# Encoder layer with gated recurrence, local attention, convolution, feed-forward and embedding gate

A Trainium2 kernel in Tile, and a series of changes to it. Each change is traced through the code, then its result is given.

The kernel streams one packed weight array through the `raw` ring and splits weights and activations into `hi` and `lo` F32R parts, so that TensorE forms near-fp32 products in PSUM. `prod_a`, `prod_t` and `prod_h` run the matrix products; `prod_h` handles the groups named in `xs` with `seven`, which replaces eight block products by seven and collects some of them in extra banks `y`. Generators in `side` are advanced one yield per `step()`, so that transposes, recurrence and attention are emitted between the weight units. SBUF pools `cst`, `wp`, `big` and `ev`, and `late` once `p1` is released, stay open beside the phase pools, and after that release all eight PSUM banks form one ring with tag `bank`. Tile derives every semaphore from the order in which the code emits reads and writes, and a tile waits for a slot of its tag at its first write.

## The inputs

The reference program's inputs, by name, type and shape:

~~~text
x: float32 [1, 256, 2048]
p: float32 [1, 1, 256, 256]
w_in: float32 [1, 2048, 16384]
conv_w: float32 [1, 3, 1024]
hg_lb_logits: float32 [1, 1024]
hg_norm_g: float32 [1, 128]
att_rel_bias: float32 [1, 8, 513]
w_branch: float32 [1, 3, 1024, 2048]
w_o: float32 [1, 2048, 2048]
w_ff1: float32 [1, 2048, 8192]
w_ff2: float32 [1, 8192, 2048]
w_ple_in: float32 [1, 256, 2048]
w_ple_gate: float32 [1, 2048, 2048]
g_mix: float32 [1, 2048]
g_ff: float32 [1, 2048]
g_ple: float32 [1, 2048]
g_final: float32 [2048]
~~~

## The kernel

This version passes the check below.

~~~python
from contextlib import ExitStack
import concourse.bass as bass
import concourse.tile as tile
from concourse import mybir
from concourse._compat import with_exitstack
F32 = mybir.dt.float32
F32R = mybir.dt.float32r
U32 = mybir.dt.uint32
AF = mybir.ActivationFunctionType
ALU = mybir.AluOpType
AX = mybir.AxisListType
P = 128
T = 256
D = 2048
NK = D // P
CW = 1024
DFF = 8192
PLE = 256
EPS = 1e-6
LB_FLOOR = 1e-30
MASK = -1e30
MAX_REL = 256
GH = 4
NFG = 4
FT = DFF // P // NFG
WARM = 8
NORM_AT = 5
NC = D // 512
TURN_AT = 2
HALF = D // 2
GATES = ((1, "hg"), (2, "at"), (0, "cv"))
SEVEN = (1, 2, 4, 6)
SEVEN_FF = (2, 4)
C_CB, C_CC, C_CH, C_HQ, C_HF, C_HI, C_HG, C_AQ, C_AK, C_AV = [1024 * i for i in range(10)]
C_GA, C_GB, C_GC = 10240, 12288, 14336
def units():
    def tile_a(name, row, col, n):
        return [("a", name, row + 1024 * j, col) for j in range(n)]
    def tile_b(name, col, row=0, n=8):
        return [("b", name, row + 256 * j, col) for j in range(n)]
    def half_b(name, col, row=0, n=8, seven=()):
        for g in range(n):
            r = row + 256 * g
            if g in seven:
                yield "c", name, (r, col), (r, col + 512)
                yield "c", name, (r + P, col + 512), (r + P, col)
            else:
                yield "b", name, r, col
                yield "b", name, r, col + 512
    out = []
    for g in range(2):
        out += tile_b("w_in", C_HI + 512 * g)
        for h in range(4 * g, 4 * g + 4):
            for c in (C_HQ, C_HF, C_HG):
                out += tile_a("w_in", 0, c + P * h, 2)
        for h in range(4 * g, 4 * g + 4):
            for c in (C_AQ, C_AK):
                out += tile_a("w_in", 0, c + P * h, 2)
        out += tile_b("w_in", C_AV + 512 * g)
    for h in range(2):
        out += half_b("w_branch", HALF * h, GATES[0][0] * CW, 4)
    for j, _ in GATES:
        for h in range(2):
            out += half_b("w_in", (C_GA, C_GB, C_GC)[j] + HALF * h, seven=SEVEN)
            if j == GATES[0][0]:
                for i in range(4 * h, 4 * h + 4):
                    for c in (C_CC, C_CH, C_CB):
                        out += tile_a("w_in", 0, c + P * i, 2)
            else:
                out += half_b("w_branch", HALF * h, j * CW, 4)
    for c in range(NC):
        out += tile_b("w_o", 512 * c)
    for c in range(NC):
        out += tile_b("w_ple_in", 512 * c, 0, 1)
    for f in range(NFG):
        for h in range(2):
            out += half_b("w_ff1", f * 2048 + HALF * h, seven=SEVEN_FF)
        for h in range(2):
            out += half_b("w_ff2", HALF * h, f * 2048, seven=SEVEN_FF)
    for c in range(NC):
        out += tile_b("w_ple_gate", 512 * c)
    return out
@with_exitstack
def encoder_kernel(ctx: ExitStack, tc: tile.TileContext, xT, xtok, pT, wst, gains, gfin, convw, lblog,
                   normg, relb, out):
    nc = tc.nc
    V, S, G, PE = nc.vector, nc.scalar, nc.gpsimd, nc.tensor
    cst = ctx.enter_context(tc.tile_pool(name="cst", bufs=1))
    wp = ctx.enter_context(tc.tile_pool(name="wp", bufs=5))
    big = ctx.enter_context(tc.tile_pool(name="big", bufs=1))
    ev = ctx.enter_context(tc.tile_pool(name="ev", bufs=7))
    PS = bass.MemoryType.PSUM
    acc = tc.alloc_tile_pool(name="acc", bufs=4, space=PS, reuse_waits="tile")
    bgp = tc.alloc_tile_pool(name="bgp", bufs=2, space=PS, reuse_waits="tile")
    class Banks:
        def __init__(self, pool, name):
            self.pool, self.name = pool, name
        def tile(self, shape, dtype, name):
            return self.pool.tile(shape, dtype, name=self.name, tag="bank")
    def tt(out_, a, b, op):
        V.tensor_tensor(out_, a, b, op=op)
    gn = cst.tile([P, 3, NK], F32, name="gn")
    zeros = cst.tile([P, P], F32, name="zeros")
    V.memset(zeros, 0.0)
    wz = bgp.tile([P, 512], F32, name="bg")
    for _ in range(WARM):
        PE.matmul(wz[:, 0:P], zeros, zeros, start=True, stop=True)
    warm = cst.tile([P, 2], F32, name="warm")
    V.memset(warm, 1.0)
    S.activation(warm[:, 0:1], warm[:, 1:2], AF.Copy)
    g_mix, g_ff, g_ple = (gn[:, j, :] for j in range(3))
    xr = big.tile([P, NK, T], F32, name="xr", tag="b16", bufs=2)
    class Stream:
        def __init__(self):
            self.n = 0
            self.raw = None
        def whole(self):
            assert self.n % 2 == 0 and self.n >= 8
            raw = wp.tile([P, 2, 1024], F32, name="raw", bufs=3)
            nc.sync.dma_start(raw, wst[self.n // 2].rearrange("p (a b) -> p a b", a=2))
            self.n += 2
            return raw.rearrange("p a b -> p (a b)")
        def unit(self, hi=None, lo=None, adds=False):
            r, half = divmod(self.n, 2)
            if half == 0:
                self.raw = wp.tile([P, 2, 1024], F32, name="raw", bufs=3)
                if r == 0:
                    for k in range(4):
                        a, b = divmod(k, 2)
                        w = slice(512 * b, 512 * b + 512)
                        nc.sync.dma_start(self.raw[:, a, w], wst[0, :, 512 * k:512 * k + 512])
                        if k == 0:
                            nc.sync.dma_start(gn, gains)
                        load_x(k, 1)
                elif r < 4:
                    for j in range(2):
                        load_x(4 * r + 2 * j, 2)
                        nc.sync.dma_start(self.raw[:, j, :], wst[r, :, 1024 * j:1024 * j + 1024])
                else:
                    nc.sync.dma_start(self.raw, wst[r].rearrange("p (a b) -> p a b", a=2))
            self.n += 1
            raw = self.raw[:, half, :]
            if hi is None:
                hi = wp.tile([P, 1024], F32R, name="hi")
            if lo is None:
                lo = wp.tile([P, 1024], F32R, name="lo")
            if adds:
                assert r >= 4
                S.activation(lo, raw, AF.Copy, scale=-1.0)
                G.dma_start(lo, raw, accum_op=ALU.add)
                S.activation(hi, raw, AF.Copy)
                return hi, lo
            m = 2 if r < 4 else 1
            for j in range(m):
                w = slice(1024 // m * j, 1024 // m * (j + 1))
                if r < 4:
                    k = 4 * r + 2 * half + j
                    split(XN[:, k, :], xr[:, k, :], g_mix[:, k:k + 1])
                S.activation(hi[:, w], raw[:, w], AF.Copy)
                tt(lo[:, w], raw[:, w], hi[:, w].bitcast(F32), ALU.subtract)
            return hi, lo
    XN = big.tile([P, NK, 512], F32R, name="XN", tag="b32")
    def load_x(k, n):
        nc.sync.dma_start(xr[:, k:k + n, :], xT[:, k:k + n, :])
    def split(dst, src, gain=None):
        if gain is None:
            S.activation(dst[:, 0:T], src, AF.Copy)
            tt(dst[:, T:2 * T], src, dst[:, 0:T].bitcast(F32), ALU.subtract)
        else:
            S.activation(dst[:, 0:T], src, AF.Copy, scale=gain)
            V.scalar_tensor_tensor(dst[:, T:2 * T], src, gain, dst[:, 0:T].bitcast(F32),
                                   op0=ALU.mult, op1=ALU.subtract)
    def wide(name="wide"):
        return ev.tile([P, 512], F32, name=name, tag="w2")
    def narrow(name):
        return wide(name)[:, 0:T]
    stream = Stream()
    nxt = stream.unit
    def mm_a(ps, unit, x, k0, nk=8, first=False, last=False, w0=0):
        hi, lo = unit
        for j in range(nk):
            w = slice(w0 + P * j, w0 + P * j + P)
            k = k0 + j
            PE.matmul(ps, hi[:, w], x[:, k, :], start=first and j == 0, stop=False,
                      skip_group_check=True)
            PE.matmul(ps[:, 0:T], lo[:, w], x[:, k, 0:T], start=False, stop=last and j == nk - 1,
                      skip_group_check=True)
    def joined(ps):
        t = narrow("t")
        S.activation(t, ps[:, T:2 * T], AF.Copy)
        s = narrow("s")
        tt(s, ps[:, 0:T], t, ALU.add)
        return s
    def prod_a(x, n=2):
        ps = acc.tile([P, 512], F32, name="ps")
        for j in range(n):
            mm_a(ps, nxt(), x, 8 * j, first=j == 0, last=j == n - 1)
            if j < n - 1:
                step()
        return joined(ps)
    side = []
    def step():
        for it in side[:]:
            if next(it, StopIteration) is StopIteration:
                side.remove(it)
    def mm_b(ps, unit, x, k0, t, first=False, last=False):
        hi, lo = unit
        for j in range(2):
            k = k0 + j
            w = slice(512 * j, 512 * j + 512)
            xh, xl = block(x, k, t)
            PE.matmul(ps, xh, hi[:, w], start=first and j == 0, stop=False)
            PE.matmul(ps, xh, lo[:, w], start=False, stop=False)
            PE.matmul(ps, xl, hi[:, w], start=False, stop=last and j == 1)
    def prod_t(x, n=8):
        ps = [acc.tile([P, 512], F32, name="ps") for _ in range(2)]
        for u in range(n):
            unit = nxt()
            for t in range(2):
                mm_b(ps[t], unit, x, 2 * u, t, first=u == 0, last=u == n - 1)
            step()
        return ps
    def mm3(ps, x, w, first=False, last=False):
        PE.matmul(ps, x[0], w[0], start=first, stop=False)
        PE.matmul(ps, x[0], w[1], start=False, stop=False)
        PE.matmul(ps, x[1], w[0], start=False, stop=last)
    def block(x, k, t):
        if isinstance(x, list):
            x, k = x[k // 8], k % 8
        return x[:, k, P * t:P * t + P], x[:, k, T + P * t:T + P * t + P]
    def split_w(w, n):
        hi = wp.tile([P, 1024], F32R, name="hi")
        lo = wp.tile([P, 1024], F32R, name="lo")
        S.activation(hi[:, 0:n], w, AF.Copy)
        tt(lo[:, 0:n], w, hi[:, 0:n].bitcast(F32), ALU.subtract)
        return [(hi[:, a:a + 512], lo[:, a:a + 512]) for a in range(0, n, 512)]
    def seven(c, y, x, k, xs, first, last):
        raw = stream.whole()
        b11, = split_w(raw[:, 0:512], 512)
        mm3(y[0], block(x, k, 0), b11, first, last)
        t13 = twp.tile([P, 1024], F32, name="tw", bufs=2)
        tt(t13, raw[:, 512:1536], raw[:, 0:1024], ALU.subtract)
        b22, b21 = split_w(raw[:, 1024:2048], 1024)
        mm3(c[1], (xs[:, 3, :], xs[:, 7, :]), b22)
        mm3(c[0], block(x, k + 1, 0), b21)
        t24 = twp.tile([P, 1024], F32, name="tw", bufs=2)
        tt(t24[:, 0:512], raw[:, 1024:1536], t13[:, 0:512], ALU.subtract)
        tt(t24[:, 512:1024], raw[:, 1536:2048], t24[:, 0:512], ALU.subtract)
        t1, t3 = split_w(t13, 1024)
        mm3(y[1], (xs[:, 0, :], xs[:, 4, :]), t1, first, last)
        mm3(y[3], (xs[:, 2, :], xs[:, 6, :]), t3, first, last)
        t2, t4 = split_w(t24, 1024)
        mm3(y[2], (xs[:, 1, :], xs[:, 5, :]), t2, first, last)
        mm3(c[2], block(x, k + 1, 1), t4)
    def forms(xs, a):
        f = ev.tile([P, 4, P], F32, name="f", tag="w2")
        tt(f[:, 0, :], a[:, 0, P:T], a[:, 1, P:T], ALU.add)
        tt(f[:, 1, :], f[:, 0, :], a[:, 0, 0:P], ALU.subtract)
        tt(f[:, 2, :], a[:, 0, 0:P], a[:, 0, P:T], ALU.subtract)
        tt(f[:, 3, :], a[:, 1, 0:P], f[:, 1, :], ALU.subtract)
        S.activation(xs[:, 0:4, :], f, AF.Copy)
        tt(xs[:, 4:8, :], f, xs[:, 0:4, :].bitcast(F32), ALU.subtract)
    def prod_h(x, n=8, xs={}, adds=False, into=None):
        c = [acc.tile([P, 512], F32, name="ps") for _ in range(4)]
        y = o = None
        for g in range(n):
            if g in xs:
                if y is None:
                    y = [acc.tile([P, 512], F32, name="ps") for _ in range(4)]
                seven(c, y, x, 2 * g, xs[g], g == min(xs), g == max(xs))
                step()
                continue
            for h in range(2):
                unit = nxt(adds=adds and h == 0)
                for t in range(2):
                    mm_b(c[2 * t + h], unit, x, 2 * g, t, first=g == 0, last=g == n - 1)
                step()
            if xs and g > max(xs) and o is None:
                o = [wide("o") for _ in range(4)]
                S.activation(o[0], y[0], AF.Copy)
                tt(o[1], y[2], o[0], ALU.add)
                tt(o[2], y[3], o[1], ALU.add)
                tt(o[1], y[1], o[1], ALU.add)
                tt(o[3], y[1], o[2], ALU.add)
                if into:
                    for i in range(4):
                        tt(into[i], into[i], o[i], ALU.add)
                    o = into
        if not xs:
            return c
        for i in range(4):
            tt(o[i], c[i], o[i], ALU.add)
        return o
    def prod_b(x, dst):
        ps = prod_t(x)
        def evacuate():
            yield
            yield
            for t in range(2):
                S.activation(dst[:, t, :], ps[t], AF.Copy, scale=rcol[:, t:t + 1])
        side.append(evacuate())
    def turn(src, c, put, at=TURN_AT):
        for _ in range(at):
            yield
        for q in range(2):
            pt = bgp.tile([P, 2, T], F32, name="bg")
            for b in range(2):
                for t in range(2):
                    PE.transpose(pt[:, b, P * t:P * t + P],
                                 src[t][:, P * (2 * q + b):P * (2 * q + b) + P], ident)
            put(4 * c + 2 * q, pt)
    ident = cst.tile([P, P], F32, name="ident")
    ones_d = cst.tile([P, P], F32, name="ones_d")
    mask1 = cst.tile([P, 64], F32, name="mask1")
    masks = {H: cst.tile([P, 3, 32 // H], F32, name=f"mask{H}") for H in (2, 8, 32)}
    epst = cst.tile([P, 1], F32, name="epst")
    G.memset(ones_d, 1.0 / D)
    G.memset(epst, EPS)
    G.memset(ident, 1.0)
    G.affine_select(out=ident, in_=ident, compare_op=ALU.is_equal, fill=0.0, base=0,
                    pattern=[[-1, P]], channel_multiplier=1)
    def block_mask(m, step, lo, n):
        count = m.shape[1]
        G.memset(m, 1.0)
        G.affine_select(out=m, in_=m, compare_op=ALU.is_ge, fill=0.0, base=-lo,
                        pattern=[[-step, count]], channel_multiplier=1)
        G.affine_select(out=m, in_=m, compare_op=ALU.is_ge, fill=0.0, base=lo + n - 1,
                        pattern=[[step, count]], channel_multiplier=-1)
    block_mask(mask1, 2, 0, 1)
    for H, m in masks.items():
        for j in range(3):
            block_mask(m[:, j, :], 4 * H, j * H, H)
    rstd = cst.tile([P, T], F32, name="rstd")
    rcol = cst.tile([P, 2], F32, name="rcol")
    def norm1():
        for _ in range(NORM_AT):
            yield
        a = p1.tile([P, 4, T], F32, name="sq4", tag="aq")
        S.activation(a, xr[:, 0:4, :], AF.Square)
        for r in range(1, 4):
            yield
            b = p1.tile([P, 4, T], F32, name="sq4", tag=("ak", "av")[r % 2])
            S.activation(b, xr[:, 4 * r:4 * r + 4, :], AF.Square)
            tt(a, a, b, ALU.add)
        tt(a[:, 0:2], a[:, 0:2], a[:, 2:4], ALU.add)
        tt(a[:, 0], a[:, 0], a[:, 1], ALU.add)
        S.activation(rstd, mean_square(a[:, 0]), AF.Sqrt, bias=epst)
        V.reciprocal(rstd, rstd)
        yield
        pc = bgp.tile([P, 512], F32, name="bg")
        for t in range(2):
            PE.matmul(pc[:, t:t + 1], rstd[:, P * t:P * t + P], ones_d[:, 0:1], start=True, stop=True)
        S.activation(rcol, pc[:, 0:2], AF.Copy, scale=float(D // P))
    def mean_square(ss):
        pr = bgp.tile([P, 512], F32, name="bg")
        PE.matmul(pr[:, 0:T], ones_d, ss, start=True, stop=True)
        return pr[:, 0:T]
    yhg = big.tile([P, 8, 512], F32R, name="yhg", tag="b16", bufs=2)
    yat = big.tile([P, 8, 512], F32R, name="yat", tag="b16", bufs=2)
    p1 = tc.alloc_tile_pool(name="p1", bufs=1, reuse_waits="tile")
    def scaled(dst):
        tt(dst, prod_a(XN), rstd, ALU.mult)
        step()
    cw = cst.tile([P, 3, 8], F32, name="cw")
    lbl = cst.tile([P, 8], F32, name="lbl")
    ng = cst.tile([P, 1], F32, name="ng")
    lb = cst.tile([P, 8], F32, name="lb")
    le = cst.tile([P, 8], F32, name="le")
    lr = cst.tile([P, 8], F32, name="lr")
    lbf = cst.tile([P, 8], F32, name="lbf")
    oml = cst.tile([P, 8], F32, name="oml")
    def small_inputs():
        nc.sync.dma_start(cw, convw)
        nc.sync.dma_start(lbl, lblog)
        nc.sync.dma_start(ng, normg)
        tt(lb, lbl, lbl, ALU.subtract)
        S.activation(le, lb, AF.Exp)
        V.reciprocal(lr, le)
        tt(le, le, lr, ALU.mult)
        tt(lb, le, le, ALU.subtract)
        V.tensor_scalar(lbf, lb, LB_FLOOR, None, op0=ALU.max)
        V.tensor_scalar(oml, lb, -1.0, 1.0, op0=ALU.mult, op1=ALU.add)
    def hgrn(g, W, q, f, k, sg, v):
        n8 = 2 * GH
        AT = p1.tile([P, n8, P], F32, name="AT")
        X = p1.tile([P, GH, P], F32, name="X")
        G.memset(AT, 0.0)
        qa, ka, fa = (a.rearrange("p h t -> p (h t)") for a in (q, k, f))
        Wt = W.rearrange("p (h t) c -> p h t c", t=2)
        def scores(t):
            pl = bgp.tile([P, GH, T], F32, name="pl", bufs=1)
            for h in range(GH):
                PE.matmul(pl[:, h, 0:192], k[:, h, P * t:P * t + P], W[:, 2 * h + t, :],
                          start=True, stop=True)
            return pl, AT[:, GH * t:GH * t + GH, :]
        q2, k2, f2 = (a.rearrange("p (n two) -> p n two", two=2) for a in (qa, ka, fa))
        tt(q.rearrange("p h (t c) -> p h t c", t=2), Wt[:, :, :, 0:P],
           f.rearrange("p h (t c) -> p h t c", t=2), ALU.mult)
        S.activation(W[:, :, P:192], q2[:, :, 1].rearrange("p (c n) -> p c n", n=64), AF.Copy)
        yield
        yield
        id_b = ident.bitcast(U32)[:, None, :].to_broadcast([P, GH, P])
        m_b = mask1.bitcast(U32)[:, None, :].to_broadcast([P, GH, 64])
        for t in range(2):
            pl, at = scores(t)
            V.copy_predicated(at, id_b, pl[:, :, 0:P])
            V.copy_predicated(at.rearrange("p h (n two) -> p h n two", two=2)[:, :, :, 1], m_b,
                              pl[:, :, P:192])
            if t == 0:
                yield
        tt(q2[:, :, 1], q2[:, :, 1], f2[:, :, 0], ALU.mult)
        tt(k2[:, :, 0], k2[:, :, 0], f2[:, :, 1], ALU.mult)
        tot = p1.tile([P, GH * T // 2], F32, name="tot2")
        tt(tot, f2[:, :, 0], f2[:, :, 1], ALU.mult)
        for H in (2, 8, 32):
            n, nb = GH * T // (4 * H), 32 // H
            q4, k4 = (a.rearrange("p (n j i) -> p n j i", j=4, i=H) for a in (qa, ka))
            W6 = W.rearrange("p c (b j i) -> p (c b) j i", j=6, i=H)
            t4 = tot.rearrange("p (n j) -> p n j", j=4)
            def over(a, m):
                return a.to_broadcast([P, a.shape[1], m, H])
            S.activation(W6[:, :, 0:2, :], q4[:, :, 1:3, :], AF.Copy)
            S.activation(W6[:, :, 3, :], q4[:, :, 3, :], AF.Copy)
            tt(W6[:, :, 2::3, :], q4[:, :, 2:4, :], over(t4[:, :, 1:3, None], 2), ALU.mult)
            tt(W6[:, :, 4, :], W6[:, :, 5, :], t4[:, :, 1:2].to_broadcast([P, n, H]), ALU.mult)
            if H < 32:
                u = p1.tile([P, n, 2], F32, name=f"u{H}")
                nt = p1.tile([P, n], F32, name=f"tot{4 * H}")
                tt(u[:, :, 1], t4[:, :, 2], t4[:, :, 3], ALU.mult)
                tt(u[:, :, 0], t4[:, :, 1], u[:, :, 1], ALU.mult)
                tt(nt, t4[:, :, 0], u[:, :, 0], ALU.mult)
            else:
                u = p1.tile([P, n, 2], F32, name=f"u{H}")
                tt(u[:, :, 1], t4[:, :, 2], t4[:, :, 3], ALU.mult)
                tt(u[:, :, 0], t4[:, :, 1], u[:, :, 1], ALU.mult)
            yield
            yield
            mk = masks[H].bitcast(U32)
            for t in range(2):
                pl, at = scores(t)
                a4 = at.rearrange("p h (b j i) -> p h b j i", j=4, i=H)
                p6 = pl[:, :, 0:192].rearrange("p h (b j i) -> p h b j i", j=6, i=H)
                for j, (tq, sk) in enumerate(((1, 0), (2, 1), (2, 0), (3, 2), (3, 0), (3, 1))):
                    m = mk[:, sk, None, :, None].to_broadcast([P, GH, nb, H])
                    V.copy_predicated(a4[:, :, :, tq, :], m, p6[:, :, :, j, :])
                if t == 0:
                    yield
            ks = slice(0, n, 2) if H == 32 else slice(0, n)
            qs = slice(1, n, 2) if H == 32 else slice(0, n)
            tt(q4[:, qs, 1:4, :], W6[:, qs, 0:5:2, :], over(t4[:, qs, 0:1, None], 3), ALU.mult)
            tt(k4[:, ks, 2, :], k4[:, ks, 2, :],
               t4[:, ks, 3:4].to_broadcast([P, k4[:, ks].shape[1], H]), ALU.mult)
            tt(k4[:, ks, 0:2, :], k4[:, ks, 0:2, :], over(u[:, ks, :, None], 2), ALU.mult)
            if H < 32:
                tot = nt
        yield
        pl = bgp.tile([P, GH, P], F32, name="bg")
        for h in range(GH):
            PE.matmul(pl[:, h, :], k[:, h, 0:P], q[:, h, P:T], start=True, stop=True)
        S.activation(X, pl, AF.Copy)
        yield
        yield
        os = p1.tile([P, 2, GH, P], F32, name="os", tag="W")
        ms = p1.tile([P, 2, GH], F32, name="ms")
        for t in range(2):
            po = bgp.tile([P, GH, P], F32, name="bg")
            for h in range(GH):
                v0, v1 = (v[:, u, P * h:P * h + P] for u in range(2))
                if t:
                    PE.matmul(po[:, h, :], X[:, h, :], v0, start=True, stop=False)
                    PE.matmul(po[:, h, :], AT[:, GH + h, :], v1, start=False, stop=True)
                else:
                    PE.matmul(po[:, h, :], AT[:, h, :], v0, start=True, stop=True)
            for h in range(GH):
                S.activation(os[:, t, h, :], po[:, h, :], AF.Square, accum_out=ms[:, t, h:h + 1])
            S.activation(ms[:, t, :], ms[:, t, :], AF.Sqrt, scale=1.0 / P, bias=epst)
            V.reciprocal(ms[:, t, :], ms[:, t, :])
            for h in range(GH):
                S.activation(os[:, t, h, :], po[:, h, :], AF.Copy, scale=ms[:, t, h:h + 1])
            yield
        for t in range(2):
            c = slice(P * t, P * t + P)
            pt = bgp.tile([P, GH, P], F32, name="bg")
            for h in range(GH):
                PE.transpose(pt[:, h, :], os[:, t, h, :], ident)
            y = k[:, :, c]
            V.scalar_tensor_tensor(y, pt, ng, sg[:, :, c], op0=ALU.mult, op1=ALU.mult)
            hi = yhg[:, GH * g:GH * g + GH, c]
            S.activation(hi, y, AF.Copy)
            tt(yhg[:, GH * g:GH * g + GH, T + P * t:T + P * t + P], y, hi.bitcast(F32),
               ALU.subtract)
            yield
    def attention(h, q, k, sT):
        yield
        scale = P ** -0.5
        bias = p1.tile([P, T], F32, name="bias", bufs=2)
        nc.sync.dma_start(bias, relb[h])
        G.memset(bias[0:64, 192:256], MASK)
        ps = bgp.tile([P, 512], F32, name="bg")
        PE.matmul(ps[:, 0:P], q[:, 0:P], k[:, 0:P], start=True, stop=True)
        PE.matmul(ps[:, P:384], q[:, P:T], k, start=True, stop=True)
        s = p1.tile([P, 384], F32, name="s_at", bufs=2)
        V.scalar_tensor_tensor(s[:, 0:P], ps[:, 0:P], scale, bias[:, P:T], op0=ALU.mult,
                               op1=ALU.add)
        V.scalar_tensor_tensor(s[:, P:384], ps[:, P:384], scale, bias, op0=ALU.mult,
                               op1=ALU.add)
        st = p1.tile([P, 8], F32, name="st", bufs=2)
        for i, (a, b) in enumerate(((0, P), (P, 384))):
            V.tensor_reduce(st[:, i:i + 1], s[:, a:b], axis=AX.X, op=ALU.max, negate=True)
            S.activation(s[:, a:b], s[:, a:b], AF.Exp, bias=st[:, i:i + 1],
                         accum_out=st[:, 2 + i:3 + i])
        V.reciprocal(st[:, 4:6], st[:, 2:4])
        for i, (a, b) in enumerate(((0, P), (P, 384))):
            S.activation(s[:, a:b], s[:, a:b], AF.Copy, scale=st[:, 4 + i:5 + i])
        yield
        yield
        yield
        pt = bgp.tile([P, 512], F32, name="bg")
        for i in range(3):
            PE.transpose(pt[:, P * i:P * i + P], s[:, P * i:P * i + P], ident)
        S.activation(sT, pt[:, 0:384], AF.Copy)
    side.append(norm1())
    for g in range(2):
        hv = p1.tile([P, 2, 512], F32, name="hv")
        hq = p1.tile([P, GH, T], F32, name="hq")
        hw = p1.tile([P, 2 * GH, 192], F32, name="W")
        hf = p1.tile([P, GH, T], F32, name="hf")
        hk = p1.tile([P, GH, T], F32, name="hk")
        hs = p1.tile([P, GH, T], F32, name="hs")
        prod_b(XN, hv)
        if g == 0:
            small_inputs()
        for j in range(GH):
            h = GH * g + j
            tt(hw[:, 2 * j:2 * j + 2, 0:P], prod_a(XN).rearrange("p (t c) -> p t c", t=2),
               rstd.rearrange("p (t c) -> p t c", t=2), ALU.mult)
            step()
            z = narrow("z")
            scaled(z)
            S.activation(hf[:, j, :], z, AF.Sigmoid)
            V.tensor_scalar(hf[:, j, :], hf[:, j, :], oml[:, h:h + 1], lbf[:, h:h + 1],
                            op0=ALU.mult, op1=ALU.add)
            S.activation(hk[:, j, :], z, AF.Sigmoid, scale=-1.0)
            V.tensor_scalar(hk[:, j, :], hk[:, j, :], oml[:, h:h + 1], None, op0=ALU.mult)
            z = narrow("z")
            scaled(z)
            S.activation(hs[:, j, :], z, AF.Sigmoid)
            tt(hs[:, j, :], hs[:, j, :], z, ALU.mult)
        side.append(hgrn(g, hw, hq, hf, hk, hs, hv))
        av = p1.tile([P, 2, 512], F32, name="av")
        aq = p1.tile([P, GH, T], F32, name="aq")
        ak = p1.tile([P, GH, T], F32, name="ak")
        aw = p1.tile([P, GH, 384], F32, name="aw")
        for j in range(GH):
            scaled(aq[:, j, :])
            scaled(ak[:, j, :])
            side.append(attention(GH * g + j, aq[:, j, :], ak[:, j, :], aw[:, j, :]))
        prod_b(XN, av)
        while side:
            step()
        for j in range(GH):
            po = bgp.tile([P, 512], F32, name="bg")
            v0, v1 = (av[:, t, P * j:P * j + P] for t in range(2))
            PE.matmul(po[:, 0:T], v0, aw[:, j, 0:T], start=True, stop=False,
                      skip_group_check=True)
            PE.matmul(po[:, P:T], v1, aw[:, j, T:384], start=False, stop=True,
                      skip_group_check=True)
            split(yat[:, GH * g + j, :], po[:, 0:T])
    p1.release()
    bgp.release()
    acc.release()
    psum = tc.alloc_tile_pool(name="psum", bufs=8, space=PS, reuse_waits="tile")
    acc, bgp = Banks(psum, "ps"), Banks(psum, "bg")
    late = tc.alloc_tile_pool(name="late", bufs=1, reuse_waits="tile")
    p2 = tc.alloc_tile_pool(name="p2", bufs=1, reuse_waits="tile")
    twp = p2
    XS = {g: p2.tile([P, 8, P], F32R, name=f"XS{g}") for g in SEVEN}
    def rescale():
        for g in range(NK // 2):
            hi, lo = (XN[:, 2 * g:2 * g + 2, a:a + T] for a in (0, T))
            a = ev.tile([P, 2, T], F32, name="a", tag="w2")
            tt(a, hi.bitcast(F32), lo.bitcast(F32), ALU.add)
            tt(a, a, rstd[:, None, :].to_broadcast([P, 2, T]), ALU.mult)
            S.activation(hi, a, AF.Copy)
            tt(lo, a, hi.bitcast(F32), ALU.subtract)
            yield
            if g in SEVEN:
                forms(XS[g], a)
            yield
    m = p2.tile([P, 2, D], F32, name="m")
    side.append(rescale())
    for h in range(2):
        for q, b in enumerate(prod_h(yhg, 4, adds=True)):
            c = HALF * h + 512 * (q % 2)
            S.activation(m[:, q // 2, c:c + 512], b, AF.Copy)
    while side:
        step()
    ycv = late.tile([P, 8, 512], F32R, name="ycv", tag="c16")
    def conv(i):
        u = p2.tile([P, 2 * T], F32, name="u")
        y = narrow("z")
        G.memset(u[:, 0:2], 0.0)
        cc = prod_a(XN)
        step()
        tt(u[:, 2:T + 2], prod_a(XN), cc, ALU.mult)
        step()
        V.tensor_scalar(y, u[:, 2:T + 2], cw[:, 2, i:i + 1], None, op0=ALU.mult)
        V.scalar_tensor_tensor(y, u[:, 1:T + 1], cw[:, 1, i:i + 1], y, op0=ALU.mult, op1=ALU.add)
        V.scalar_tensor_tensor(y, u[:, 0:T], cw[:, 0, i:i + 1], y, op0=ALU.mult, op1=ALU.add)
        tt(y, prod_a(XN), y, ALU.mult)
        step()
        split(ycv[:, i, :], y)
    M = [None] * 2
    def put_m(k, pt):
        k, m = k % 8, M[k // 8]
        hi = m[:, k:k + 2, 0:T]
        S.activation(hi, pt, AF.Copy)
        tt(m[:, k:k + 2, T:2 * T], pt, hi.bitcast(F32), ALU.subtract)
    for i, (_, y) in enumerate(GATES):
        for h in range(2):
            sg = prod_h(XN, xs=XS)
            for s in sg:
                S.activation(s, s, AF.Sigmoid)
            ps = prod_h({"at": yat, "cv": ycv}[y], 4) if i else None
            for t in range(2):
                for n in range(2):
                    c = HALF * h + 512 * n
                    dst, s = m[:, t, c:c + 512], sg[2 * t + n]
                    if i == 0:
                        tt(dst, dst, s, ALU.mult)
                    else:
                        tt(s, ps[2 * t + n], s, ALU.mult)
                        tt(dst, dst, s, ALU.add)
            if i == 0:
                for c in range(4 * h, 4 * h + 4):
                    conv(c)
            if i == 2:
                M[h] = big.tile([P, 8, 512], F32R, name=f"M{h}", tag="b16", bufs=2)
                for c in (2 * h, 2 * h + 1):
                    side.append(turn([m[:, t, 512 * c:512 * c + 512] for t in range(2)], c, put_m))
    while side:
        step()
    p2.release()
    hh = late.tile([P, 2, D], F32, name="hh", tag="c16")
    for t in range(2):
        nc.sync.dma_start(hh[:, t, :], xtok[:, t, :])
    XF = big.tile([P, NK, 512], F32R, name="XF", tag="b32")
    def put_split(dst, gain=None, xs={}):
        def put(k, pt):
            d, i = (dst[k // 8], k % 8) if isinstance(dst, list) else (dst, k)
            if gain is not None and k // 2 not in xs:
                for b in range(2):
                    split(d[:, i + b, :], pt[:, b, :], gain[:, k + b:k + b + 1])
                return
            hi = d[:, i:i + 2, 0:T]
            if k // 2 in xs:
                a = ev.tile([P, 2, T], F32, name="a", tag="w2")
                for b in range(2):
                    g = 1.0 if gain is None else gain[:, k + b:k + b + 1]
                    S.activation(a[:, b, :], pt[:, b, :], AF.Copy, scale=g)
                pt = a
            S.activation(hi, pt, AF.Copy)
            tt(d[:, i:i + 2, T:2 * T], pt, hi.bitcast(F32), ALU.subtract)
            if k // 2 in xs:
                forms(xs[k // 2], pt)
        return put
    def chunk(c, t):
        return hh[:, t, 512 * c:512 * c + 512]
    def add_square(ss, c, t):
        junk = wide()
        S.activation(junk, chunk(c, t), AF.Square, accum_out=ss[:, t, c:c + 1])
    def mean_rows(dst, ss, t):
        V.tensor_reduce(dst[:, t:t + 1], ss[:, t, :], axis=AX.X, op=ALU.add)
        V.tensor_scalar(dst[:, t:t + 1], dst[:, t:t + 1], 1.0 / D, EPS, op0=ALU.mult, op1=ALU.add)
    def inverse_rms(dst, ss, t):
        mean_rows(dst, ss, t)
        S.activation(dst[:, t:t + 1], dst[:, t:t + 1], AF.Sqrt)
        V.reciprocal(dst[:, t:t + 1], dst[:, t:t + 1])
    p3 = tc.alloc_tile_pool(name="p3", bufs=1, reuse_waits="tile")
    PX = p3.tile([P, 2, 512], F32R, name="PX")
    pr = ev.tile([P, 2, T], F32, name="pr", tag="w2")
    nc.sync.dma_start(pr, pT)
    for k in range(2):
        split(PX[:, k, :], pr[:, k, :])
    ss = cst.tile([P, 2, NC], F32, name="ss")
    for c in range(NC):
        ps = prod_t(M)
        for t in range(2):
            tt(chunk(c, t), ps[t], chunk(c, t), ALU.add)
            add_square(ss, c, t)
    pe = big.tile([P, 2, D], F32, name="pe", tag="b16", bufs=2)
    XFS = {g: p3.tile([P, 8, P], F32R, name=f"XFS{g}") for g in SEVEN_FF}
    put_xf = put_split(XF, g_ff, XFS)
    r2 = cst.tile([P, 2], F32, name="r2")
    for t in range(2):
        inverse_rms(r2, ss, t)
    def turn_xf(c):
        hs = [wide("hs") for _ in range(2)]
        for t in range(2):
            S.activation(hs[t], chunk(c, t), AF.Copy, scale=r2[:, t:t + 1])
        return turn(hs, c, put_xf, 0)
    for c in range(NC):
        ps = prod_t(PX, 1)
        for t in range(2):
            V.tensor_copy(pe[:, t, 512 * c:512 * c + 512], ps[t])
        if c >= 2:
            for _ in turn_xf(c - 2):
                pass
    side.append(turn_xf(2))
    side.append(turn_xf(3))
    twp = p3
    A = [big.tile([P, FT // 2, 512], F32R, name="A0", tag="b16", bufs=2),
         p3.tile([P, FT // 2, 512], F32R, name="A1")]
    AS = {g: p3.tile([P, 8, P], F32R, name=f"AS{g}") for g in SEVEN_FF}
    for f in range(NFG):
        for h in range(2):
            o = prod_h(XF, xs=XFS)
            for s in o:
                S.activation(s, s, AF.Relu)
                S.activation(s, s, AF.Square)
            for n in range(2):
                side.append(turn([o[n], o[2 + n]], 2 * h + n, put_split(A, None, AS), 3))
        if f == NFG - 1:
            XG = big.tile([P, NK, 512], F32R, name="XG", tag="b32")
        for h in range(2):
            prod_h(A, xs=AS, into=[chunk(2 * h + n, t) for t in range(2) for n in range(2)])
            if f == NFG - 1:
                for c in (2 * h, 2 * h + 1):
                    side.append(turn([chunk(c, t) for t in range(2)], c, put_split(XG, g_ple),
                                     3))
                    for t in range(2):
                        add_square(ss, c, t)
    r3 = cst.tile([P, 2], F32, name="r3")
    ss2 = cst.tile([P, 2, NC], F32, name="ss2")
    rf = cst.tile([P, 2], F32, name="rf")
    def gated(c, t, ps):
        sg = wide()
        S.activation(sg, ps, AF.Sigmoid, scale=r3[:, t:t + 1])
        tt(sg, sg, pe[:, t, 512 * c:512 * c + 512], ALU.mult)
        tt(chunk(c, t), chunk(c, t), sg, ALU.add)
        add_square(ss2, c, t)
    def write(t):
        c = NC - 1
        V.scalar_tensor_tensor(chunk(c, t), chunk(c, t), rf[:, t:t + 1], gf[:, 512 * c:D],
                               op0=ALU.mult, op1=ALU.mult)
        nc.sync.dma_start(out[:, t, 512 * c:D], chunk(c, t))
        for i in range(c):
            if i % 2:
                V.tensor_scalar(chunk(i, t), chunk(i, t), rf[:, t:t + 1], None, op0=ALU.mult)
            else:
                S.activation(chunk(i, t), chunk(i, t), AF.Copy, scale=rf[:, t:t + 1])
            nc.sync.dma_start(out[:, t, 512 * i:512 * i + 512], chunk(i, t))
    p3.release()
    pf = tc.alloc_tile_pool(name="pf", bufs=1, reuse_waits="tile")
    gf = pf.tile([P, D], F32, name="gf")
    nc.sync.dma_start(gf, gfin.to_broadcast([P, D]))
    for t in range(2):
        inverse_rms(r3, ss, t)
    for c in range(NC - 1):
        ps = prod_t(XG)
        for t in range(2):
            gated(c, t, ps[t])
            tt(chunk(c, t), chunk(c, t), gf[:, 512 * c:512 * c + 512], ALU.mult)
    p4 = tc.alloc_tile_pool(name="p4", bufs=1, reuse_waits="tile")
    his = p4.tile([P, 6, 1024], F32R, name="his")
    los = big.tile([P, 4, 1024], F32R, name="los", tag="b16", bufs=2)
    los2 = p4.tile([P, 2, 1024], F32R, name="los2")
    ps = [acc.tile([P, 512], F32, name="ps") for _ in range(2)]
    us = []
    for u in range(8):
        us.append(nxt(his[:, u, :], los[:, u, :] if u < 4 else los2[:, u - 4, :]) if u < 6 else nxt())
        mm_b(ps[0], us[u], XG, 2 * u, 0, first=u == 0, last=u == 7)
    gated(NC - 1, 0, ps[0])
    for u in range(8):
        mm_b(ps[1], us[u], XG, 2 * u, 1, first=u == 0, last=u == 7)
    inverse_rms(rf, ss2, 0)
    write(0)
    gated(NC - 1, 1, ps[1])
    inverse_rms(rf, ss2, 1)
    write(1)
    p4.release()
    pf.release()
    late.release()
    psum.release()
def kernel(**inputs):
    import numpy as np
    import concourse.bacc as bacc
    from concourse.bass_utils import run_bass_kernel_spmd
    a = {k: np.asarray(v) for k, v in inputs.items()}
    w = {k: a[k].reshape(-1, a[k].shape[-1]) for k in
         ("w_in", "w_branch", "w_o", "w_ff1", "w_ff2", "w_ple_in", "w_ple_gate")}
    us = units()
    assert len(us) % 2 == 0
    wst = np.empty((len(us) // 2, P, 2, 1024), np.float32)
    for n, (kind, name, *at) in enumerate(us):
        m, dst = w[name], wst[n // 2, :, n % 2, :]
        if kind == "a":
            r, c = at
            dst.reshape(P, 8, P)[:] = m[r:r + 1024, c:c + P].reshape(8, P, P).transpose(1, 0, 2)
        elif kind == "c":
            for i, (r, c) in enumerate(at):
                dst[:, 512 * i:512 * i + 512] = m[r:r + P, c:c + 512]
        else:
            r, c = at
            dst.reshape(P, 2, 512)[:] = m[r:r + 256, c:c + 512].reshape(2, P, 512).transpose(1, 0, 2)
    def feature_major(m, n):
        return np.ascontiguousarray(m.reshape(T, n, P).transpose(2, 1, 0))
    def token_major(m):
        return np.ascontiguousarray(m.reshape(2, P, -1).transpose(1, 0, 2))
    def per_partition(v, n):
        return v.reshape(n, P).T
    arrays = {
        "xT": feature_major(a["x"][0], NK),
        "xtok": token_major(a["x"][0]),
        "pT": feature_major(a["p"][0, 0], 2),
        "wst": wst.reshape(-1, P, 2048),
        "gains": np.ascontiguousarray(np.stack(
            [per_partition(a[k].reshape(-1), NK) for k in ("g_mix", "g_ff", "g_ple")], 1)),
        "gfin": a["g_final"].reshape(1, D),
        "convw": np.ascontiguousarray(np.stack([per_partition(a["conv_w"][0, j], 8) for j in range(3)], 1)),
        "lblog": np.ascontiguousarray(per_partition(a["hg_lb_logits"][0], 8)),
        "normg": np.ascontiguousarray(a["hg_norm_g"][0].reshape(P, 1)),
        "relb": np.ascontiguousarray(a["att_rel_bias"][0][
            :, MAX_REL + P + np.arange(P)[:, None] - np.arange(T)[None, :]]),
    }
    nc = bacc.Bacc("TRN2", target_bir_lowering=False, num_devices=1)
    args = [nc.dram_tensor(k, v.shape, F32, kind="ExternalInput").ap() for k, v in arrays.items()]
    out = nc.dram_tensor("out", (P, 2, D), F32, kind="ExternalOutput").ap()
    with tile.TileContext(nc) as tc:
        encoder_kernel(tc, *args, out)
    r = run_bass_kernel_spmd(nc, [arrays], core_ids=[0])
    o = r.results[0]["out"]
    return np.ascontiguousarray(o.transpose(1, 0, 2)).reshape(1, T, D)
~~~

## The check

Each version is built for the chip and then run in the instruction-level simulator with its race detector on. The run must end, and the outputs must be finite and agree with the reference within bounds. A version can fail by a data race (a PSUM bank conflict among them), a semaphore race, a deadlock, NaN or inf, wrong values, a read of memory that it has not written, or a refusal by the build. The simulator fills memory that was never written with NaN and refuses most reads of bytes that still belong to an earlier tile. Tile gives a tile its slot at its first write; tiles of one tag take their slots in the order in which the code first writes them, while other ready work may be reordered; a deadlock over slots is found when the kernel is built.

## Change 1, to the kernel above

~~~diff
--- before.py
+++ after.py
@@ -88,7 +88,7 @@
     cst = ctx.enter_context(tc.tile_pool(name="cst", bufs=1))
     wp = ctx.enter_context(tc.tile_pool(name="wp", bufs=5))
     big = ctx.enter_context(tc.tile_pool(name="big", bufs=1))
-    ev = ctx.enter_context(tc.tile_pool(name="ev", bufs=7))
+    ev = ctx.enter_context(tc.tile_pool(name="ev", bufs=8))
     PS = bass.MemoryType.PSUM
     acc = tc.alloc_tile_pool(name="acc", bufs=4, space=PS, reuse_waits="tile")
     bgp = tc.alloc_tile_pool(name="bgp", bufs=2, space=PS, reuse_waits="tile")
@@ -198,6 +198,18 @@
             if j < n - 1:
                 step()
         return joined(ps)
+    def prods(x, n):
+        p0 = acc.tile([P, 512], F32, name="ps")
+        p1 = acc.tile([P, 512], F32, name="ps")
+        for j in range(2):
+            mm_a(p0, nxt(), x, 8 * j, first=j == 0, last=j == 1)
+            mm_a(p1, nxt(), x, 8 * j, first=j == 0, last=j == 1)
+            while side:
+                step()
+        yield 0, joined(p0)
+        yield 1, joined(p1)
+        for i in range(2, n):
+            yield i, prod_a(x)
     side = []
     def step():
         for it in side[:]:
~~~

The change raises `ev` from seven slots to eight and adds a generator `prods`, which nothing in the kernel calls. Two things are to be checked: whether `ev` with its added slot still fits in SBUF beside `cst`, `wp`, `big`, `late` and `p3` at the fullest point, and whether defining `prods`, with its local names `p0` and `p1`, leaves the pool `p1` and the emitted instructions unchanged.

`ev` has one tag, `w2`, of [P, 512] F32 tiles, so eight slots take 16 KiB. `wp` takes 24 KiB for `raw` and 20 each for `hi` and `lo`; `big` takes 32 for `b16` and 32 for `b32`; `late` takes 16. `p3` holds `PX` 4, `XFS` 8, `A1` 16, `AS` 8 and `tw` 8, together 44. That is 204 KiB, and the `cst` tiles, each rounded up to 32 bytes, add 3,872 bytes. The sum is 207.8 KiB, inside the roughly 208 KiB that the Trainium skill's SBUF page gives as usable. Beside `p1`, about 59 KiB with `late` not yet open, the sum is 206.8. In code order at most six `w2` tiles are live, so no write lacks a slot.

`prods` contains `yield`, so its body runs only when a caller iterates it, and no line calls it. Its assignments make `p0` and `p1` local to it. The pool `p1` is bound in `encoder_kernel`, and `norm1`, `hgrn` and `attention` read that binding. The definition emits no instruction and takes no tile.

Verdict: it passes the check.

Result: the version passed the check.

## Change 2, to the kernel above

~~~diff
--- before.py
+++ after.py
@@ -719,7 +719,7 @@
                 S.activation(s, s, AF.Relu)
                 S.activation(s, s, AF.Square)
             for n in range(2):
-                side.append(turn([o[n], o[2 + n]], 2 * h + n, put_split(A, None, AS), 3))
+                side.append(turn([o[n], o[2 + n]], 2 * h + n, put_split(A, None, AS), 4 + n))
         if f == NFG - 1:
             XG = big.tile([P, NK, 512], F32R, name="XG", tag="b32")
         for h in range(2):
@@ -727,7 +727,7 @@
             if f == NFG - 1:
                 for c in (2 * h, 2 * h + 1):
                     side.append(turn([chunk(c, t) for t in range(2)], c, put_split(XG, g_ple),
-                                     3))
+                                     4 + c % 2))
                     for t in range(2):
                         add_square(ss, c, t)
     r3 = cst.tile([P, 2], F32, name="r3")
~~~

The change delays the `turn` generators that fill `A` and `XG` from three steps to four or five. Two things are to be checked: whether every `turn` filling `A` and `AS` can get a `psum` bank while `prod_h` holds `c` and `y`, before `seven` needs its result, and whether `XG` blocks 8 to 15 are written before `prod_t(XG)` reads them.

`turn` yields `at` times and emits its transposes in step `at` + 1: step 5 for `n` = 0, step 6 for `n` = 1. In `prod_h(XF, xs=XFS)` groups 0 and 1 take four steps, and step 5 follows `seven` of group 2. By then four `c` and four `y` tiles fill all 8 banks. The turns of chunks 0 and 1 arrive here in the call for `h` = 1.

Chunk 0's first `bg` needs a bank. `y` is released by the reads into `o` after group 5, and `c` by the final additions to `o`. But `o` has tag `w2`, and chunk 1 writes `a` and `f` of that tag earlier in the code, since `k` = 4 lies in group 2 of `AS`. `a` reads chunk 1's `bg`, which queues behind chunk 0's. So `bg` waits for `y`, `y` for `o`, `o` for `a`, and `a` for `bg`.

`XG` is faulty too: chunk 2's turn runs after `u` = 4 has read blocks 8 and 9. That needs a run, and the circle stops the build first.

Verdict: it deadlocks.

Result: the version deadlocked.

~~~text
DeadlockException: Deadlock detected!
Tile bg_8891 (needed by I-8892, InstMatmult from kernel.py::309) is waiting for a slot of tag 'bank' of pool 'psum' (bufs=8); all of that tag's slots are held by ps_8771, ps_8772, ps_8773, ps_8774, ps_8843, ps_8844, ps_8845, ps_8846.
Tile hi_9217 (needed by I-9219, InstActivation from kernel.py::234) is waiting for a slot of tag 'hi' (without tag= or offset=, a tile's tag is its name) of pool 'wp' (bufs=5); all of that tag's slots are held by hi_9136, hi_9152, hi_9170, hi_9186, hi_9208.
Tile raw_9366 (needed by I-9367, InstDMACopy from kernel.py::140) is waiting for a slot of tag 'raw' (without tag= or offset=, a tile's tag is its name) of pool 'wp' (bufs=3); all of that tag's slots are held by raw_9206, raw_9274, raw_9322.
[cut]
~~~

## Change 3, to the kernel above

~~~diff
--- before.py
+++ after.py
@@ -597,7 +597,7 @@
         step()
     ycv = late.tile([P, 8, 512], F32R, name="ycv", tag="c16")
     def conv(i):
-        u = p2.tile([P, 2 * T], F32, name="u")
+        u = wide("u")
         y = narrow("z")
         G.memset(u[:, 0:2], 0.0)
         cc = prod_a(XN)
@@ -666,9 +666,10 @@
         return put
     def chunk(c, t):
         return hh[:, t, 512 * c:512 * c + 512]
-    def add_square(ss, c, t):
+    def add_square(ss, c, t, w=slice(0, 512), at=None):
+        at = c if at is None else at
         junk = wide()
-        S.activation(junk, chunk(c, t), AF.Square, accum_out=ss[:, t, c:c + 1])
+        S.activation(junk[:, w], chunk(c, t)[:, w], AF.Square, accum_out=ss[:, t, at:at + 1])
     def mean_rows(dst, ss, t):
         V.tensor_reduce(dst[:, t:t + 1], ss[:, t, :], axis=AX.X, op=ALU.add)
         V.tensor_scalar(dst[:, t:t + 1], dst[:, t:t + 1], 1.0 / D, EPS, op0=ALU.mult, op1=ALU.add)
~~~

The change moves `u` in `conv` from its own `p2` buffer to the `ev` ring through `wide`, and gives `add_square` optional column-range and destination arguments. Two things are to be checked: whether seven `ev` slots hold `u` together with `z`, `t` and `s` across the three `prod_a` calls without a circular wait, and whether existing `add_square` calls still cover the full chunk and write column `c`.

`wide("u")` gives [P, 512] F32, the shape that `[P, 2 * T]` gave. In `conv` the `w2` tiles are first written in the order `u`, `t`, `cc`, `t`, `s`, `y`, `t`, `s`; `y` is named early but written only by `V.tensor_scalar`. The second `prod_a` is the peak: `u`, `cc`, `t` and `s`, four of seven slots. The third has `y`, `t` and `s`, because the last tap has already read `u`. `side` is empty here: `while side:` drained it, and `i == 0` appends nothing. No other `w2` tile is held, since the `sg` tiles are read before the `conv` loop. `G.memset` fills columns 0 and 1 and the product fills 2 to 257; the taps read only 0 to 257, so no byte from the slot's earlier owner is read.

Every printed call of `add_square` passes three arguments. Then `w` is 0 to 512 and `at` becomes `c`, so the square covers the whole chunk and `accum_out` is `ss[:, t, c:c + 1]`. Both `ss` and `ss2` get all `NC` columns.

Verdict: it passes the check.

Result: the version passed the check.

## Change 4, to the kernel above

~~~diff
--- before.py
+++ after.py
@@ -727,7 +727,7 @@
             if f == NFG - 1:
                 for c in (2 * h, 2 * h + 1):
                     side.append(turn([chunk(c, t) for t in range(2)], c, put_split(XG, g_ple),
-                                     3))
+                                     4 + c % 2))
                     for t in range(2):
                         add_square(ss, c, t)
     r3 = cst.tile([P, 2], F32, name="r3")
~~~

The change delays the `turn` generators that fill `XG` from three steps to four for even column chunks and five for odd ones. Two things are to be checked: whether the turns of chunks 0 and 1 can get `psum` banks beside `c` and `y` of the second `prod_h(A)`, and whether the turns of chunks 2 and 3 write each `XG` block before `prod_t(XG)` reads it.

The turns of chunks 0 and 1 run in steps 5 and 6 of the second `prod_h(A, ...)`. Step 5 follows `seven` of group 2, when four `c` and four `y` hold all 8 banks, so `bg` must wait. These turns read `hh`, and `put_split(XG, g_ple)` with empty `xs` calls `split` straight from `pt`, taking no `w2` tile. The four `o` therefore find slots among seven, and groups 3 to 5 read `A` and `AS` written earlier. `y` is read after group 5 and hands its banks to `bg`, so no circle forms.

The turns of chunks 2 and 3 are appended after that call, and the next steps are those of `prod_t(XG)`. Unit `u` reads blocks 2u and 2u + 1 and then steps. Chunk 2 yields four times and writes blocks 8 to 11 in step 5, after `u` = 4 has read 8 and 9. Tile orders these in code order, read first. `XG` has the single `b32` slot that `XF` held, so those bytes still belong to `XF`. A chip would multiply by old feed-forward inputs and return wrong values.

Verdict: it reads memory that it has not written, or goes out of bounds.

Result: the version read memory that it had not written, or went out of bounds.

~~~text
RuntimeError: Attempt to read data for sbuf tensor XG_13186 (id: 2127) accessed memory that's potentially conflicting with
  - XF_7658 (line 647, id: 1207)
~~~

## Change 5, to the kernel above

~~~diff
--- before.py
+++ after.py
@@ -30,7 +30,7 @@
 HALF = D // 2
 GATES = ((1, "hg"), (2, "at"), (0, "cv"))
 SEVEN = (1, 2, 4, 6)
-SEVEN_FF = (2, 4)
+SEVEN_FF = (2, 3, 5)
 C_CB, C_CC, C_CH, C_HQ, C_HF, C_HI, C_HG, C_AQ, C_AK, C_AV = [1024 * i for i in range(10)]
 C_GA, C_GB, C_GC = 10240, 12288, 14336
 def units():
@@ -88,7 +88,7 @@
     cst = ctx.enter_context(tc.tile_pool(name="cst", bufs=1))
     wp = ctx.enter_context(tc.tile_pool(name="wp", bufs=5))
     big = ctx.enter_context(tc.tile_pool(name="big", bufs=1))
-    ev = ctx.enter_context(tc.tile_pool(name="ev", bufs=7))
+    ev = ctx.enter_context(tc.tile_pool(name="ev", bufs=6))
     PS = bass.MemoryType.PSUM
     acc = tc.alloc_tile_pool(name="acc", bufs=4, space=PS, reuse_waits="tile")
     bgp = tc.alloc_tile_pool(name="bgp", bufs=2, space=PS, reuse_waits="tile")
@@ -597,7 +597,7 @@
         step()
     ycv = late.tile([P, 8, 512], F32R, name="ycv", tag="c16")
     def conv(i):
-        u = p2.tile([P, 2 * T], F32, name="u")
+        u = wide("u")
         y = narrow("z")
         G.memset(u[:, 0:2], 0.0)
         cc = prod_a(XN)
@@ -677,7 +677,7 @@
         S.activation(dst[:, t:t + 1], dst[:, t:t + 1], AF.Sqrt)
         V.reciprocal(dst[:, t:t + 1], dst[:, t:t + 1])
     p3 = tc.alloc_tile_pool(name="p3", bufs=1, reuse_waits="tile")
-    PX = p3.tile([P, 2, 512], F32R, name="PX")
+    PX = p3.tile([P, 2, 512], F32R, name="PX", tag="as0")
     pr = ev.tile([P, 2, T], F32, name="pr", tag="w2")
     nc.sync.dma_start(pr, pT)
     for k in range(2):
@@ -711,7 +711,7 @@
     twp = p3
     A = [big.tile([P, FT // 2, 512], F32R, name="A0", tag="b16", bufs=2),
          p3.tile([P, FT // 2, 512], F32R, name="A1")]
-    AS = {g: p3.tile([P, 8, P], F32R, name=f"AS{g}") for g in SEVEN_FF}
+    AS = {g: p3.tile([P, 8, P], F32R, name=f"AS{g}", tag=f"as{i}") for i, g in enumerate(SEVEN_FF)}
     for f in range(NFG):
         for h in range(2):
             o = prod_h(XF, xs=XFS)
~~~

The change sets `SEVEN_FF` to three groups, cuts `ev` to six slots, moves `u` of `conv` into `ev`, and lets `PX` share tag `as0` with `AS[2]`. Two things are to be checked: whether six `ev` slots serve `u`, `hs`, `o`, `a` and `f` without a circular wait, and whether `p3`, with the added `XFS` and `AS` tiles, fits in SBUF beside the other open pools.

Tag `w2` is written in code order, so live tiles in that order count. `conv` peaks at four: `u`, `cc`, `t` and `s`. `turn_xf(2)` and `turn_xf(3)` leave four `hs`; chunk 2 now writes `a` and `f` at `k` = 10, after its last transposes have read its own two `hs`, so again four are live. The turns into `A` behave alike: chunk 1 has two `o` plus `a` and `f` at `k` = 4, and chunk 2 adds its pair when only chunk 3's two `o` remain. A new `o` set is four. Six slots suffice. These turns run in step 4, before `seven` of group 2 takes the `y` banks.

`p3` now holds `as0` to `as2` 12 KiB, `XFS` 12, `A1` 16 and `tw` 8, together 48. With `wp` 64, `big` 64, `ev` 12, `late` 16 and `cst` 3.8 the sum is 207.8 KiB, within the roughly 208 of the Trainium skill's SBUF page. `PX` and `AS[2]` are 4 KiB each, and `prod_t(PX, 1)` makes its last read before any `turn` writes `AS[2]`.

Verdict: it passes the check.

Result: the version passed the check.

## Change 6, on top of change 5

~~~diff
--- before.py
+++ after.py
@@ -677,7 +677,7 @@
         S.activation(dst[:, t:t + 1], dst[:, t:t + 1], AF.Sqrt)
         V.reciprocal(dst[:, t:t + 1], dst[:, t:t + 1])
     p3 = tc.alloc_tile_pool(name="p3", bufs=1, reuse_waits="tile")
-    PX = p3.tile([P, 2, 512], F32R, name="PX", tag="as0")
+    PX = p3.tile([P, 2, 512], F32R, name="PX")
     pr = ev.tile([P, 2, T], F32, name="pr", tag="w2")
     nc.sync.dma_start(pr, pT)
     for k in range(2):
~~~

The change removes the tag `as0` from `PX`, so `PX` has its own slot in `p3` and no longer shares one with `AS[2]`. Two things are to be checked: whether `AS[2]`, now alone under `as0`, is written by `forms` before `seven` reads it, and whether `p3` with a separate `PX` fits in SBUF beside `cst`, `wp`, `big`, `ev` and `late`.

`AS[2]` covers blocks 4 and 5, which chunk 1 delivers at `k` = 4. Its `turn` is appended after the first `prod_h(XF, xs=XFS)` and runs in step 4 of the second, where `put` calls `forms(xs[k // 2], pt)`. The reader, `seven` for group 2, comes in the later `prod_h(A, xs=AS, ...)`. Tile sees the write first, so this order holds whether or not `PX` shares the tag.

A pool of `bufs=1` reserves one slot for each tag whose tiles name no other `bufs`, whatever the lifetimes. Without `tag="as0"`, `PX` is its own tag of 2 × 512 × 4 bytes, 4 KiB. `p3` then needs `PX` 4, `XFS2`, `XFS3` and `XFS5` 12, `A1` 16, `as0` to `as2` 12, and two `tw` 8: 52 KiB. Open below it are `wp` 64, `big` 64, `ev` 12, `late` 16 and `cst` 3.8, almost 160 KiB. The Trainium skill's SBUF page leaves about 208 KiB usable, so little more than 48 remains. The pool is some 4 KiB too large, exactly the slot that `PX` shared in the version it starts from, and `p3` cannot be placed.

Verdict: the build refuses it.

Result: the version was refused by the build.

~~~text
ValueError: Not enough space for pool "p3" with 52 kb per partition, max_allocated=0 in MemoryType.SB. There was 48.0625 kb per partition left
  Pool allocated at kernel.py:679
  line 830, in kernel: encoder_kernel(tc, *args, out)
~~~
